# A change to a kernel

A Trainium2 kernel in Tile. Each change is traced through the code before it is run; then its result is given, and at the end why.

## The inputs

From the reference program:

~~~python
D_MODEL = 1024
BATCH = 1
SEQ = 512
DEPTH = 1
PLE_DIM = 256
ATTN_HEADS = 8
ATTN_KV_HEADS = 2
ATTN_HEAD_DIM = 64
ATTN_GROUPS = ATTN_HEADS // ATTN_KV_HEADS
WINDOW = 128
ATTN_BLOCK = 128
ROPE_THETA = 10000.0
DN_HEADS = 4
DN_HEAD_DIM = 128
DN_CONV = 4
DN_CHUNK = 64
D_FF = 4 * D_MODEL
EPS = 1e-6
ATTN_Q = ATTN_HEADS * ATTN_HEAD_DIM
ATTN_KV = ATTN_KV_HEADS * ATTN_HEAD_DIM
DN_W = DN_HEADS * DN_HEAD_DIM
MIX_WIDTH = ATTN_Q + DN_W
SPLIT_SIZES = (ATTN_Q, ATTN_KV, ATTN_KV, DN_W, DN_W, DN_W, DN_W, DN_HEADS, DN_HEADS)
D_IN = sum(SPLIT_SIZES)
CONV_CH = 3 * DN_W
RET_HEADS = 4
RET_DK = 128
RET_DV = 256
RET_CHUNK = 128
DIFF_HEADS = 4
DIFF_DK = 128
DIFF_DV = 256
Q_BLOCK = 128
N_GROUPS = 4
EXPERTS_PER_GROUP = 8
N_EXPERTS = 32
TOP_K = 2
D_EXPERT = 512
MOE_BLOCK = 128
RET_QK = 512
RET_V = 1024
DIFF_QK = 1024
DIFF_V = 1024
IN_OFFSETS = (512, 1024, 2048, 3072, 4096, 5120, 6144, 7168)
D_IN_2 = 8192
_drawn_inputs = setup_inputs
def setup_inputs(seed=0):
    out = dict(first_inputs(seed))
    for name, value in second_inputs(seed + 1).items():
        if name != "x":
            out[name + "_2"] = value
    return out
def setup_inputs(seed=0):
    import zlib
    import numpy as np
    out = dict(_drawn_inputs(seed))
    spreads = {}
    factors = {'sinks': 4.029,
     'norm_ple': 12.241,
     'lam_k2_2': 2.759,
     'diff_norm_2': 3.633,
     'b_router_expert_2': 3.697,
     'norm_final_2': 8.466,
     'b_router_group_2': 3.398}
    for name, (base, spread) in spreads.items():
        noise = np.random.default_rng([zlib.crc32(name.encode()), seed]).standard_normal(out[name].shape)
        drawn = base * np.exp(spread * noise) if base else spread * noise
        out[name] = __import__('jax').numpy.asarray(drawn.astype(out[name].dtype))
    for name, factor in factors.items():
        out[name] = (out[name] * factor).astype(out[name].dtype)
    return out
~~~

## The kernel

This version passes the check below. Parts that the changes do not touch are left out, as marked.

~~~python
from contextlib import ExitStack
import numpy as np
import concourse.bass as bass
import concourse.tile as tile
from concourse import mybir
from concourse._compat import with_exitstack
F32 = mybir.dt.float32
F32R = mybir.dt.float32r
I32 = mybir.dt.int32
AF = mybir.ActivationFunctionType
ALU = mybir.AluOpType
AX = mybir.AxisListType
PSUM = bass.MemoryType.PSUM
P = 128
S = 512
NT = S // P
D = 1024
KT = D // P
# ... lines 19 to 25 stand in the diff
WARM = (12, 14, 5)
THEN = 0
SILU = 1
ORDER = (0, 1, 2, 3, 4, 5)
STEPS = (0, 1, 2, 3, 4, 5, "r01", 6, 7, "s0", "s1", "r23", "s2", "s3")
BYPOOL = (0, 2)
# ... lines 32 to 52 stand in the diff
        if runs and k == runs[-1][0] + runs[-1][2] and m[k] == runs[-1][1] + runs[-1][2]:
            runs[-1][2] += 1
        else:
            runs.append([k, m[k], 1])
# ... lines 57 to 68 left out
_CONSTS1 = [("madd", 128), ("lev", 7 * 128), ("utri", 128), ("sel_last", 128), ("mask_s", 256)]
_CONSTSR = [("cos1", 512)]
_CONSTSS = [("sin1", 512)]
# ... lines 72 to 78 stand in the diff
        off[k] = (n, w)
        n += w
    return off, n
_GROUPS = {"c0": _CONSTS0, "c1": _CONSTS1, "cr": _CONSTSR, "cs": _CONSTSS, "c3": _CONSTS3, "c4": _CONSTS4, "c5": _CONSTS5, "c2": _CONSTS2}
_COFF = {g: _offsets(spec) for g, spec in _GROUPS.items()}
_CGRP = {k: g for g, spec in _GROUPS.items() for k, _ in spec}
def _const_tables():
    f32 = np.float32
    p = np.arange(P)[:, None]
    x = np.arange(P)[None, :]
    t = {}
    t["ident"] = (p == x).astype(f32)
    t["madd"] = np.where(p <= x, 0.0, NEG).astype(f32)
    lev = []
    for i in range(7):
        s = 1 << i
        lev.append(((x // (2 * s) == p // (2 * s)) & ((x // s) % 2 == 1) & ((p // s) % 2 == 0)).astype(f32))
    t["lev"] = np.concatenate(lev, 1)
    t["utri"] = (p <= x).astype(f32)
    t["sel_last"] = np.broadcast_to((p == P - 1), (P, P)).astype(f32)
    half = 32
    inv = (f32(1.0) / (f32(10000.0) ** (np.arange(half, dtype=f32) * f32(2.0 / 64)))).astype(f32)
    ang = (np.arange(S, dtype=f32)[None, :] * inv[np.arange(P) % half][:, None]).astype(f32)
    sgn = np.where((np.arange(P) % 64) < half, -1.0, 1.0)[:, None]
    t["cos1"] = np.cos(ang.astype(np.float64)).astype(f32)
    t["sin1"] = (np.sin(ang.astype(np.float64)) * sgn).astype(f32)
    xw = np.arange(256)[None, :]
    t["mask_s"] = np.where((xw > p) & (xw <= p + P), 0.0, NEG).astype(f32)
    xd = np.arange(512)[None, :]
    t["mask_d"] = np.where(xd <= 384 + p, 0.0, NEG).astype(f32)
    gamma = (1.0 - np.exp2(-5.0 - np.arange(4))).astype(f32).astype(np.float64)
    rel = (xd - p).astype(np.float64)
    t["ret"] = np.concatenate(
        [np.where(rel >= 0, np.exp(np.log(g) * np.maximum(rel, 0.0)), 0.0) * (128.0 ** -0.5) for g in gamma],
        1).astype(f32)
    inv2 = (f32(10000.0) ** (-np.arange(0, 128, 2, dtype=f32) / f32(128))).astype(f32)
# ... lines 115 to 122 stand in the diff
    u["iota_g"] = np.broadcast_to(np.arange(4, dtype=f32)[None] - f32(NE // 8), (P, 4))
    u["iota_s"] = np.broadcast_to(np.arange(P, dtype=f32)[None], (P, P))
# ... lines 125 to 134 stand in the diff
    k, n = w.shape
    return np.ascontiguousarray(w.reshape(k // P, P, n // P, P).transpose(1, 2, 0, 3)).reshape(P, -1)
def _col(v):
    return v.reshape(-1, P).T
def _bc(v):
    v = np.asarray(v).reshape(1, -1)
    return np.broadcast_to(v, (P, v.shape[1]))
def _pack(I):
    A = {}
    I = {k: np.asarray(v) for k, v in I.items()}
    A["xT"] = np.ascontiguousarray(I["x"][0].T.reshape(KT, P, S).transpose(1, 0, 2)).reshape(P, -1)
    A["pT"] = np.ascontiguousarray(I["p"][0, 0].T.reshape(2, P, S).transpose(1, 0, 2)).reshape(P, -1)
    w = I["w_in"][0]
    aq, ak, av, dq, dk, dv, dz, db, da = np.split(w, np.cumsum([512, 128, 128, 512, 512, 512, 512, 4, 4])[:-1], axis=1)
    order = [0, 4, 1, 5, 2, 6, 3, 7]
    aq = aq.reshape(D, 8, 64)[:, order].reshape(D, 512)
    dba = np.concatenate([db, da, np.zeros((D, 120), w.dtype)], 1)
    A["w_in"] = _wt(np.concatenate([dba, av, dk, dq, dv, ak, aq, dz], 1))
    wo = I["w_o"][0]
    wo = np.concatenate([wo[:512].reshape(8, 64, D)[order].reshape(512, D), wo[512:]], 0)
    A["w_o"] = np.concatenate([_wt(wo[:512]), _wt(wo[512:])], 1)
# ... lines 156 to 166 left out
    parts = []
# ... lines 168 to 226 left out
    for _ in main:
        i += 1
        for _ in range(n * i // steps - n * (i - 1) // steps):
            next(fill, None)
    for _ in fill:
        pass
class K:
# ... lines 234 to 238 left out
        self.ps = ctx.enter_context(tc.tile_pool(name="ps", bufs=4, space=PSUM))
        self.right = ctx.enter_context(ExitStack())
        self.wp = self.right.enter_context(self.pool("wp", "right"))
        self.hp = self.right.enter_context(self.pool("hp", "right"))
    def pool(self, name, side=None):
        return self.tc.tile_pool(name=name, bufs=1, side=side, reuse_waits="tile")
    def acc(self, name="acc"):
        return self.ps.tile([P, 512], F32, name=name, tag="acc", bufs=3)
    def pt(self, name="pt"):
        return self.ps.tile([P, 512], F32, name=name, tag="pt", bufs=5)
# ... lines 249 to 251 left out
    def c(self, name, a=0, b=None):
        g = _CGRP[name]
        o, w = _COFF[g][0][name]
        return self.ct[g][:, o + a:o + (w if b is None else b)]
# ... lines 256 to 258 left out
    def split(self, hi, lo, src, scale=None):
# ... lines 260 to 268 left out
    def wload(self, name, i):
        raw = self.wp.tile([P, 1024], F32, name="wraw", bufs=2)
# ... lines 271 to 273 left out
        hi = self.wp.tile([P, 1024], F32R, name="whi", bufs=3)
        lo = self.wp.tile([P, 1024], F32R, name="wlo", bufs=3)
# ... lines 276 to 279 left out
    def mm3(self, ps, w, uh, ul, off=0, start=True, stop=True):
# ... lines 281 to 283 left out
        for k in range(n):
            ws = slice(off + k * P, off + (k + 1) * P)
# ... lines 286 to 288 left out
    def led(self, w, uh, ul, at, fin, ps=None):
        ps = self.acc() if ps is None else ps
# ... lines 291 to 297 left out
    def rsqrt(self, pool, src, m, scale, name):
# ... lines 299 to 307 left out
        for _ in range(3):
            nc.vector.scalar_tensor_tensor(t, o, -0.5, o, op0=ALU.mult, op1=ALU.mult)
            nc.vector.tensor_mul(t, t, ms)
            last = nc.vector.scalar_tensor_tensor(o, t, 1.5, o, op0=ALU.add, op1=ALU.mult)
# ... lines 312 to 316 left out
    def rowbc(self, ps, col, n=NT):
# ... lines 318 to 323 left out
        ps = self.pt("keep")
        for _ in range(n):
            self.nc.tensor.matmul(ps[:, :P], self.ones, self.c("ident"), start=True, stop=True)
    def transposes(self, ps, srcs, ident=None):
# ... lines 328 to 331 left out
        self.ws = {0: self.wload("w_in", 0)}
# ... lines 333 to 335 left out
        self.ws[10] = self.wload("w_in", 10)
# ... lines 337 to 370 left out
    def wide(self, name):
        return self.r8.tile([P, 2048], F32, name=name, tag="r8", bufs=8)
    def norm_begin(self, gname, ap, nb=6, between=None, both=False):
# ... lines 374 to 397 left out
        def finish():
# ... lines 399 to 404 left out
            last = nc.scalar.activation(rb, pb, AF.Copy)
# ... lines 406 to 408 left out
    def mixer1(self):
        nc, tc, T = self.nc, self.tc, self.T
        with ExitStack() as es:
# ... lines 412 to 417 left out
            ws = {0: self.wsplit(self.ws[0])}
# ... lines 419 to 443 left out
            G = self.gates(ap, gb)
# ... lines 445 to 524 left out
            held = []
            for n in range(KT):
# ... lines 527 to 531 left out
                if n < NPART:
                    part = [avT, *aq][n]
# ... lines 534 to 585 left out
        be = ap.tile([P, 16], F32, name="begc")
# ... lines 587 to 606 left out
    def delta(self, ap, kT, qT, vb, G, oT):
        nc = self.nc
        H = 4
# ... lines 610 to 617 left out
        def each(ps, f):
            for h in range(H):
                a, b = f(h)
                last = nc.tensor.matmul(ps[:, h * P:(h + 1) * P], a, b, start=True, stop=True)
            return last.ins
        def prep(c):
            sl = slice(c * P, (c + 1) * P)
            col = lambda n: G[n][:, c * 4:(c + 1) * 4]
# ... lines 626 to 653 left out
            nc.vector.tensor_mul(kb, r4(pk2), bch(col("be")))
# ... lines 655 to 736 left out
    def delta_out(self, ap, oT, z, dh, dl, tmp):
        nc = self.nc
        H = 4
# ... lines 740 to 747 left out
    def sliding(self, ap, akT, aqT, avT, tmp):
# ... lines 749 to 754 left out
        col = lambda n: ap.tile([P, 4], F32, name=n, bufs=2)
# ... lines 756 to 799 left out
    def mlp(self, pp):
        nc, tc, T = self.nc, self.tc, self.T
        with ExitStack() as es:
# ... lines 803 to 811 left out
            def ada_(j):
                raw = ap.tile([P, 2 * D], F32, name="adaw", bufs=2)
# ... lines 814 to 819 left out
            for c in range(4):
                ah, al = [], []
                def up(ps):
                    t = ap.tile([P, S], F32, name="relu", tag="tmp", bufs=6)
                    last = nc.vector.scalar_tensor_tensor(t, ps, 0.0, rb, op0=ALU.max, op1=ALU.mult)
                    rooted[:] = [getattr(last, "ins", last)]
                    nc.scalar.activation(t, t, AF.Square)
                    h = ap.tile([P, S], F32R, name="ah", tag="act", bufs=20)
                    l = ap.tile([P, S], F32R, name="al", tag="act", bufs=20)
                    self.split(h, l, t)
                    ah.append(h)
                    al.append(l)
# ... lines 832 to 853 left out
                for n in range(KT):
                    ps = self.acc()
                    self.mm3(ps, self.wtile("w_down", c * KT + n), ah, al)
                    last = nc.vector.tensor_add(self.hT[n], self.hT[n], ps)
# ... lines 858 to 864 left out
    def ple(self):
        nc, tc, T = self.nc, self.tc, self.T
        with ExitStack() as es:
            ap = es.enter_context(self.pool("ple"))
            ph, pl = [[t[:, k * S:(k + 1) * S] for k in range(2)] for t in self.p2]
# ... lines 870 to 915 left out
            parts = [(st, self.ones[:, :1], slice(i, i + 1)) for i, st in enumerate((s1, s2))]
# ... lines 917 to 945 left out
            for k in range(KT):
# ... lines 947 to 952 left out
                last = nc.vector.scalar_tensor_tensor(ul[k], t, sh1[:, k:k + 1], uh[k].bitcast(F32), op0=ALU.add,
# ... lines 954 to 962 left out
    def rope_tables(self, ap):
        nc = self.nc
        if True:
# ... lines 966 to 974 left out
            rest = 2.0 * np.pi
            for _ in range(6):
                m, e = np.frexp(rest)
                part = float(np.ldexp(np.round(m * 256.0), int(e) - 8))
# ... lines 979 to 987 left out
    def mixer2(self):
        nc, tc, T = self.nc, self.tc, self.T
        uh, ul = self.u2
        H = 4
        scale = float(128.0 ** -0.5)
        with ExitStack() as es:
# ... lines 994 to 998 left out
            col = lambda n, m=4: ap.tile([P, m], F32, name=n, bufs=2)
# ... lines 1000 to 1015 left out
            def values(v):
                ws = [self.wtile("w_in2", pos[0] + i) for i in range(2)]
                pos[0] += 2
                for b in range(2):
                    ps = self.acc()
                    for j in range(2):
                        tok = slice((2 * b + j) * P, (2 * b + j + 1) * P)
# ... lines 1023 to 1079 left out
            def diff(q, k, v, oh, ol):
                aT = ap.tile([P, NT, S], F32, name="aT", tag="aT", bufs=1)
                held = {}
# ... lines 1083 to 1085 left out
                    s = [ap.tile([P, S], F32, name="ds", tag="ds", bufs=4) for _ in range(2)]
# ... lines 1087 to 1101 left out
                def turn(n):
                    nk = (n + 1) * P
                    s = held.pop(n)
                    pp = self.pt("pdt")
                    self.transposes(pp, [s[:, kt * P:(kt + 1) * P] for kt in range(n + 1)])
                    nc.scalar.activation(aT[:, 0:n + 1, n * P:(n + 1) * P],
                                         pp[:, :nk].rearrange("p (k q) -> p k q", q=P), AF.Copy)
# ... lines 1109 to 1180 left out
            dead = [ap.tile([P, S], F32, name="mo", tag=g, bufs=4) for g in ("ds", "oc") for _ in range(4)]
            dead += cut(ap.tile([P, NT, S], F32, name="mo", tag="aT", bufs=1).rearrange("p t s -> p (t s)"))
            for _ in range(2):
                dead += cut(ap.tile([P, NT, 256], F32, name="mo", tag="v", bufs=2).rearrange("p t d -> p (t d)"), 2)
# ... lines 1185 to 1189 left out
            for n in range(KT):
# ... lines 1191 to 1196 left out
                nc.vector.scalar_tensor_tensor(self.hT[n], ps, g1[:, n:n + 1], self.hT[n], op0=ALU.mult, op1=ALU.add)
            for k in range(KT):
                self.dbg(f"x1_{k}", self.hT[k])
    def moe(self):
        nc, tc, T = self.nc, self.tc, self.T
        with ExitStack() as es:
            mo = self.mo = es.enter_context(self.pool("mo"))
            with ExitStack() as sc:
                rp = sc.enter_context(self.pool("route", "right"))
                self.scraps = [[t, 0] for t in (self.cs, self.sn)]
                self.scraps += [[self.wp.tile([P, 1024], F32, name="scrap", tag=g, bufs=n), 0]
# ... lines 1208 to 1213 left out
                self.rows()
                self.x1_rows(1)
                with ExitStack() as self.late:
                    self.tables(rp, self.route(rp))
# ... lines 1218 to 1229 stand in the diff
                    nc.scalar.activation(self.g2[:, b * 512:(b + 1) * 512], pg, AF.Copy)
                    h = slice(b * HALF, (b + 1) * HALF)
                    nc.vector.tensor_copy(self.g2h[h], self.g2[h, b * 512:(b + 1) * 512])
                self.experts()
    def eload(self, src):
        raw = self.wide("eraw") if self.nraw % (8 + NMORE) < 8 else self.spare()
        self.nraw += 1
        last = self.nc.sync.dma_start(raw, src)
        self.loaded = getattr(last, "ins", last)
        return raw
    def spare(self):
        return self.extra.tile([P, 2048], F32, name="spare", bufs=NMORE)
    def scrap(self, ap, shape, name, dt=F32):
        m = int(np.prod(shape))
        for x in self.scraps:
            if x[1] + m <= x[0].shape[1]:
                t = x[0][:, x[1]:x[1] + m]
                x[1] += m
                if len(shape) > 1:
                    names = [f"x{i}" for i in range(len(shape))]
                    t = t.rearrange(f"p ({' '.join(names)}) -> p {' '.join(names)}",
                                    **dict(zip(names[1:], shape[1:])))
# ... lines 1252 to 1257 left out
    def u_slot(self, name):
        return self.hp.tile([P, S], F32, name=name, tag="u", bufs=16)
    def router_begin(self):
        nc = self.nc
        sh2 = self.mod[:, 3 * KT:4 * KT]
# ... lines 1263 to 1271 left out
        self.sh2 = sh2
# ... lines 1273 to 1295 left out
        ps = self.pt("ps_ss")
# ... lines 1297 to 1305 left out
    def route(self, ap):
        nc = self.nc
        V = nc.vector
# ... lines 1309 to 1312 left out
        b3 = lambda x, m: x.unsqueeze(2).to_broadcast([P, x.shape[1], m])
        gl = self.lg[:, :, 0:4]
        gm, gs, ge = t(NT), t(NT), t(NT, 4)
        V.tensor_reduce(gm, gl, axis=AX.X, op=ALU.max)
        eq, gi = t(NT, 4), t(NT)
        io = self.c("iota_g").unsqueeze(1).to_broadcast([P, NT, 4])
        V.tensor_tensor(eq, gl, b3(gm, 4), op=ALU.is_equal)
        V.tensor_mul(eq, eq, io)
        V.tensor_reduce(gi, eq, axis=AX.X, op=ALU.min)
        V.tensor_tensor(eq, eq, b3(gi, 4), op=ALU.is_equal)
# ... lines 1323 to 1336 left out
        V.tensor_tensor(oh, ioe, ea, op=ALU.is_equal)
        V.tensor_tensor(lt, ioe, ea, op=ALU.is_gt)
# ... lines 1339 to 1352 left out
        with self.tc.issue_after(ends.ins):
            self.keep(WARM[0])
        pm = t(NT, 2, NE)
        V.tensor_mul(pm, oh4, pr[:, :NT * NE].rearrange("p (t e) -> p t e", t=NT).unsqueeze(2)
                     .to_broadcast([P, NT, 2, NE]))
        V.tensor_reduce(lt[:, :, 0], pm.rearrange("p t k e -> p (t k) e"), axis=AX.X, op=ALU.add)
        dest = ap.tile([P, 2 * NT], I32, name="dest")
        V.tensor_copy(dest, lt[:, :, 0])
        ab = ap.tile([P, 2, 2 * NT], I32, name="ab")
# ... lines 1362 to 1369 stand in the diff
        V.tensor_tensor(ob, self.c("iota_e", 0, 8).unsqueeze(1).to_broadcast([P, 2 * NT, 8]), b3(ab[:, 0, :], 8),
# ... lines 1371 to 1381 stand in the diff
        last = V.tensor_copy(self.slot, pt[:, 0:8])
        self.late.enter_context(self.tc.issue_after(getattr(last, "ins", last)))
# ... lines 1384 to 1386 left out
        def weigh():
            gt = gs
            V.tensor_sub(ge, gl, b3(gm, 4))
# ... lines 1390 to 1394 left out
            last = nc.scalar.activation(w[:, :, 1:2], w[:, :, 1:2], AF.Exp)
            if SILU:
                with self.tc.issue_after(last.ins):
                    nc.scalar.activation(self.mo.tile([P, 1], F32, name="warm2"), self.ones[:, 0:1], AF.Silu)
            V.tensor_scalar_add(w[:, :, 0:1], w[:, :, 1:2], 1.0)
            V.reciprocal(w[:, :, 0:1], w[:, :, 0:1])
            V.tensor_mul(w[:, :, 0:1], w[:, :, 0:1], gt.unsqueeze(2))
            V.tensor_mul(w[:, :, 1:2], w[:, :, 1:2], w[:, :, 0:1])
            sw = self.mo.tile([P, 8, 2], I32, name="sw")
            wk, wr, ow = self.wk, t(2 * NT), self.ow
# ... lines 1405 to 1408 left out
                    V.tensor_sub(wr, wr if k else wf, wk[:, k, :].bitcast(F32))
            V.tensor_mul(ow, ob.unsqueeze(2).to_broadcast([P, 2 * NT, 3, 8]),
# ... lines 1411 to 1417 stand in the diff
            nc.sync.dma_start(self.tab.rearrange("(b p) c -> p b c", p=P), sw)
        return weigh
    def rows(self):
        nc = self.nc
        for t in range(NT):
            row = self.wp.tile([P, D], F32, name="h2row", tag="whi" if t % 2 else "wlo", bufs=3)
            for b in range(2):
                pp = self.acc("ph2")
                half = row[:, b * 512:(b + 1) * 512]
                self.transposes(pp, [self.xg[4 * b + k][:, t * P:(t + 1) * P] for k in range(4)])
                nc.scalar.activation(half, pp, AF.Identity, scale=self.r_ffn[:, t:t + 1])
            self.dbg(f"hr_{t}", row)
            nc.sync.dma_start(self.h2d[t * P:(t + 1) * P, :], row)
    def x1_rows(self, b):
        nc = self.nc
        for t in range(NT):
            pp = self.acc("px1")
            self.transposes(pp, [self.hT[4 * b + k][:, t * P:(t + 1) * P] for k in range(4)])
            x = self.u_slot("x1row")
            nc.scalar.activation(x, pp, AF.Copy)
            self.rowed = nc.sync.dma_start(self.x1d[t * P:(t + 1) * P, b * 512:(b + 1) * 512], x).ins
    def tables(self, ap, then):
        nc = self.nc
        V = nc.vector
        n = [0]
        def t(*shape, dt=F32):
            n[0] += 1
            return self.scrap(ap, shape, f"tb{n[0]}", dt)
        io = self.c("iota_e")
        cn = t(NE)
        V.tensor_sub(cn, self.se[:, NE:2 * NE], self.se[:, 0:NE])
        if not THEN:
            then()
# ... lines 1451 to 1457 stand in the diff
                V.scalar_tensor_tensor(key, key, top[:, i + 7:i + 8], key, op0=ALU.is_lt, op1=ALU.mult)
        ti = t(NE, dt=I32)
# ... lines 1460 to 1466 stand in the diff
        pm = t(NE)
        sp, cp = t(NE), t(NE)
        V.tensor_scalar(pm, en, ip, None, op0=ALU.is_equal)
        po = self.pt("porder")
        for i in range(2):
            last = nc.tensor.matmul(po[:, i * NE:(i + 1) * NE], self.se[0:NE, 64 + i:65 + i].to_broadcast([NE, P]), pm[0:NE],
                                    start=True, stop=True)
        if THEN:
            with self.tc.issue_after(last.ins):
                then()
        if WARM[2]:
            with self.tc.issue_after(last.ins):
# ... lines 1479 to 1481 left out
        win, left, off = t(NBLK, NE), t(NBLK, NE), t(NBLK, NE)
        b4 = lambda x: x.unsqueeze(1).to_broadcast([P, NBLK, NE])
        woff, wrow = [self.c(n).rearrange("p (b e) -> p b e", b=NBLK) for n in ("woff", "wrow")]
        V.tensor_sub(left, b4(cp), woff)
        V.tensor_tensor(off, left, wrow, op=ALU.is_le)
        V.tensor_add(win, b4(sp), woff)
        V.tensor_scalar(win, win, 2.0 * S, None, op0=ALU.min)
        V.scalar_tensor_tensor(off, off, BIG, wrow, op0=ALU.mult, op1=ALU.add)
        self.ix = self.mo.tile([P, NBLK * NE], I32, name="ix")
        V.tensor_add(self.ix.rearrange("p (b e) -> p b e", b=NBLK), win, off)
        self.iota_s = self.w_rt[:, :P]
# ... lines 1493 to 1512 stand in the diff
        nc.gpsimd.memset(t, int(BIG))
        nc.gpsimd.indirect_dma_start(
            out=t, out_offset=None, in_=self.tab[:, :], in_offset=bass.IndirectOffsetOnAxis(ap=ix, axis=0),
            bounds_check=2 * S - 1, oob_is_err=False)
# ... lines 1517 to 1528 stand in the diff
        r = slice(i % 2 * HALF, (i % 2 + 1) * HALF)
# ... lines 1530 to 1540 stand in the diff
                bounds_check=S - 1, oob_is_err=False)
            for h in range(2):
                k = slice(4 * h, 4 * h + 4)
                pp = self.pt("pxs")
# ... lines 1545 to 1593 stand in the diff
        m, r = (HALF, slice(HALF, P)) if few else (P, slice(0, P))
        pa = self.pt("paT")
        for k in range(4):
            nc.tensor.transpose(pa[:, k * P:k * P + m], s[:, k * P:(k + 1) * P], self.c("ident")[r, r])
# ... lines 1598 to 1621 stand in the diff
                    nc.vector.tensor_mul(y, ps[0], self.g2h)
                else:
                    for b in range(2):
                        cs = slice(b * 512, (b + 1) * 512)
                        nc.vector.tensor_mul(y[:, cs], ps[b], self.g2[:, cs])
            if stay:
                return y
            self.scatter(few, y, ix)
    def scatter(self, few, y, ix):
        self.nscat += 1
# ... lines 1632 to 1640 stand in the diff
                                   skip_runtime_bounds_check_because=why)
    def weights(self, e, c):
        return self.T["w_exp"][bass.ds(e, 1), :, c, :].rearrange("a p x -> p (a x)")
# ... lines 1644 to 1650 stand in the diff
            return self.weights(number[j], c)
        order = [(0, c) for c in range(4)] + [(1, c) for c in range(4)]
# ... lines 1653 to 1656 left out
        at = {u: i for i, u in enumerate(order)}
        pos = len(self.raws)
        assert list(self.raws) == order[:pos]
        def fetch(n):
            nonlocal pos
            while pos < min(n, len(order)):
                self.raws[order[pos]] = self.eload(source(*order[pos]))
                pos += 1
        def use(j, c):
            fetch(at[j, c] + 8 + NMORE)
            return self.raws.pop((j, c))
        return use, fetch
# ... lines 1669 to 1732 stand in the diff
                    i = step
                    if i not in parts:
                        parts[i] = self.pt("pl")
                        self.place(BIDE, rest[BIDE], parts[i], i)
                    self.place(NE - 1, rest[NE - 1], parts[i], i)
                    a = self.xf[i // 2][:, i % 2 * 512:(i % 2 + 1) * 512]
                    nc.vector.tensor_add(a, a, parts[i])
                    self.square(i)
                elif step[0] == "r":
                    self.roots([int(c) for c in step[1:]])
# ... lines 1743 to 1778 stand in the diff
            with (self.tc.issue_after(last) if last else ExitStack()):
                last = nc.sync.dma_start((xf, yf)[a][t], (self.x1d, self.yd)[a][t * P:(t + 1) * P, :])
                last = getattr(last, "ins", last)
        nc.sync.dma_start(self.nf[:, :D], self.T["rows"])
# ... lines 1783 to 1785 left out
        self.f = {n: self.post.tile([P, NT], F32, name="fin_" + n, bufs=1) for n in "qhwr"}
        self.f["s"] = [self.post.tile([P, NT], F32, name="fin_s", bufs=2) for _ in range(2)]
    def square(self, i):
        cs = slice(i % 2 * 512, (i % 2 + 1) * 512)
        self.nc.scalar.activation(self.nf[:, D:][:, cs], self.xf[i // 2][:, cs], AF.Square,
                                  accum_out=self.f["s"][i % 2][:, i // 2:i // 2 + 1])
    def roots(self, tiles):
# ... lines 1793 to 1795 left out
        for i in cols:
            nc.vector.tensor_scalar(q[:, i], self.f["s"][0][:, i], self.f["s"][1][:, i], 1.0 / D, op0=ALU.add, op1=ALU.mult)
        for i in cols:
            nc.vector.tensor_scalar(h[:, i], q[:, i], -0.5, -0.5 * EPS, op0=ALU.mult, op1=ALU.add)
# ... lines 1800 to 1802 left out
        for _ in range(3):
# ... lines 1804 to 1833 left out
~~~

## The check

Each version is built for the chip and then run in the instruction-level simulator with its race detector on. The run must end, and the outputs must be finite and agree with the reference within bounds. A version can fail by a data race, a semaphore race, a deadlock, NaN or inf, wrong values, a read of memory that it has not written, or a refusal by the build. The simulator fills memory that was never written with NaN and refuses most reads of bytes that still belong to an earlier tile. Tile gives a tile its slot at its first write; tiles of one tag take their slots in the order in which the code first writes them, while other ready work may be reordered; a deadlock over slots is found when the kernel is built. The race detector takes semaphore waits and drains, with what follows from them, as order. Queue order serves between TensorE's matmuls and transposes, except in the row-tile case below; on another engine it does not order a compute instruction's write after an earlier compute instruction's read, whatever the distance. It also counts as data races, when nothing orders them, two engines on one PSUM bank and 32-partition quadrant, reads included; two matmuls from different row tiles of one tiling mode into one bank and quadrant; and two Pool instructions in which different Q7 cores both read or both write the same 16 partitions, the cores being counted from each operand's start partition. A wait on an engine's compute instruction covers its earlier compute instructions. Most reads of SBUF or PSUM bytes last written under another tensor's name are refused, padding included.

## Change 1, to the kernel above

~~~diff
--- before.py
+++ after.py
@@ -19,7 +19,7 @@
 EPS = 1e-6
 NEG = -1e30
 NE = 32
-NMORE = 6
+NMORE = 8
 BIDE = NE - 2
 LEAD = (KT, 2, 1)
 HP = 60
@@ -32,21 +32,21 @@
 LOADS = [(1, 0), (1, 1), (0, 0), (0, 1), (1, 2), (0, 2), (1, 3), (0, 3)]
 XDVE = ()
 DE = 512
-AHEAD = 2
+AHEAD = 3
 NPART = 6
 NSCAN = 2
 KEEP = (1, 15, 8, 0)
-NBLK = S // P
+NBLK = 5
 BIG = 4096.0
+NX = (NBLK - 1) * NE
 HALF = P // 2
-WIDE = 7
-SECOND = (6, 11)
-_SMALL = iter(range(WIDE, NE - 2))
-RANK = {6: 0, 11: 1}
-RANK.update({j: j - 13 for j in range(15, 20)})
-RANK.update({j: next(_SMALL) for j in range(2, NE) if j not in RANK})
-FEW = [j >= 2 and RANK[j] >= WIDE for j in range(NE)]
-CAP = [HALF if FEW[j] else P for j in range(NE)]
+NFIX = 3
+PLAN = "HHHHHHHEHHHHHHHDHHHHHHHFHFHHHFHH"
+WIN = [{"H": (HALF,), "F": (P,), "E": (P, HALF), "D": (P, P)}[k] for k in PLAN]
+SECOND = [j for j in range(NE) if len(WIN[j]) > 1]
+_BY = sorted(range(NFIX, NE), key=lambda j: ("DEFH".index(PLAN[j]), j))
+RANK = {j: i for i, j in enumerate(_BY)}
+FEW = [WIN[j] == (HALF,) for j in range(NE)]
 def _runs(m):
     runs = []
     for k in sorted(m):
@@ -72,7 +72,7 @@
 _CONSTS3 = [("mask_d", 512), ("ret", 4 * 512)]
 _CONSTS4 = [("freq", 1), ("rsign", 1), ("side", 1)]
 _CONSTS2 = [("strict", 128), ("iota_g", 4), ("iota_s", 128), ("tok", 8)]
-_CONSTS5 = [("iota_x", 96), ("iota_e", 32), ("iota_f", 32), ("iota_p", 1), ("woff", 128), ("wrow", 128)]
+_CONSTS5 = [("iota_x", NX), ("iota_e", 32), ("iota_f", 32), ("iota_p", 1), ("woff", NBLK * NE), ("wrow", NBLK * NE)]
 def _offsets(spec):
     off, n = {}, 0
     for k, w in spec:
@@ -115,8 +115,8 @@
     t["freq"] = inv2[np.arange(P) % 64][:, None]
     t["rsign"] = np.where(np.arange(P) < 64, -1.0, 1.0).astype(f32)[:, None]
     u = t
-    u["iota_x"] = np.broadcast_to(1024.0 - np.arange(96, dtype=f32)[None], (P, 96)).copy()
-    u["iota_x"][:, list(SECOND)] = 0
+    u["iota_x"] = np.broadcast_to(1024.0 - np.arange(NX, dtype=f32)[None], (P, NX)).copy()
+    u["iota_x"][:, SECOND] = 0
     u["iota_e"] = np.broadcast_to(np.arange(NE, dtype=f32)[None], (P, NE))
     u["iota_f"] = u["iota_e"] - f32(NE)
     u["strict"] = (p < x).astype(f32)
@@ -125,10 +125,12 @@
     u["tok"] = (np.arange(P)[:, None] + P * (np.arange(8)[None] // 2)).astype(f32)
     u["iota_p"] = np.arange(P, dtype=f32)[:, None]
     u["side"] = (np.arange(P) >= HALF).astype(f32)[:, None]
-    few = np.array(FEW, f32)
-    u["woff"] = np.broadcast_to(np.concatenate([b * P - (b > 0) * HALF * few for b in range(NBLK)])[None], (P, NBLK * NE))
-    row = np.broadcast_to(np.arange(P, dtype=f32)[:, None], (P, NE))
-    u["wrow"] = np.concatenate([np.where(few > 0, row % HALF, row)] + [row] * (NBLK - 1), 1)
+    size = np.full((NBLK, NE), P, f32)
+    for j, w in enumerate(WIN):
+        size[:len(w), j] = w
+    u["woff"] = np.broadcast_to((np.cumsum(size, 0) - size).reshape(1, -1), (P, NBLK * NE))
+    row = np.arange(P, dtype=f32)[:, None]
+    u["wrow"] = np.where(size.reshape(1, -1) < P, row % HALF, row)
     return {g: np.ascontiguousarray(np.concatenate([t[k].reshape(P, -1) for k, _ in spec], 1), f32)
             for g, spec in _GROUPS.items()}
 def _wt(w):
@@ -1218,12 +1220,17 @@
             self.right.close()
             with ExitStack() as rs:
                 self.extra = rs.enter_context(self.pool("extra"))
+                self.rowp = rs.enter_context(self.pool("rowp", "right"))
                 self.post = rs.enter_context(self.pool("post", "right"))
+                self.xs = self.post.tile([P, KT, 9 * P], F32, name="xs")
                 self.g2 = self.post.tile([P, D], F32, name="g2row")
                 self.g2h = self.post.tile([P, 512], F32, name="g2half")
                 self.use, fetch = self.places()
+                rows = [self.spare() for _ in range(2)]
+                with self.tc.issue_after(self.rowed):
+                    fetch(6 + NMORE)
+                self.sorted_x(rows)
                 fetch(8 + NMORE)
-                self.sorted_x()
                 for b in range(2):
                     pg = self.pt("pg2")
                     self.rowbc(pg, self.mod[:, 5 * KT + 4 * b:5 * KT + 4 * b + 4], 4)
@@ -1362,8 +1369,9 @@
         V.tensor_scalar(ab[:, 0, :], dest, 7, None, op0=ALU.logical_shift_right)
         V.tensor_scalar(ab[:, 1, :], dest, 127, None, op0=ALU.bitwise_and)
         ob = t(2 * NT, 8)
-        hot, osr = [self.wp.tile([P, 1024], F32R, name="hot", tag=g, bufs=3) for g in ("whi", "wlo")]
-        osr = osr.rearrange("p (a m) -> p a m", a=2 * NT)
+        hot, *osr = [self.u_slot("hot").bitcast(F32R) for _ in range(3)]
+        four = osr
+        osr = [x.rearrange("p (a m) -> p a m", a=NT)[:, i] for x in osr for i in range(NT)]
         obr = hot[:, :64].rearrange("p (a m) -> p a m", a=2 * NT)
         self.ow = hot[:, 64:256].rearrange("p (a k m) -> p a k m", a=2 * NT, k=3)
         self.wk = hot[:, 256:280].rearrange("p (k a) -> p k a", k=3)
@@ -1371,11 +1379,11 @@
                         op=ALU.is_equal)
         V.tensor_mul(obr, ob, b3(self.c("tok"), 8))
         for a in range(0, 2 * NT, 4):
-            V.tensor_tensor(osr[:, a:a + 4], self.c("iota_s").unsqueeze(1).to_broadcast([P, 4, P]), b3(ab[:, 1, a:a + 4], P),
+            V.tensor_tensor(four[a // 4].rearrange("p (a m) -> p a m", a=4), self.c("iota_s").unsqueeze(1).to_broadcast([P, 4, P]), b3(ab[:, 1, a:a + 4], P),
                             op=ALU.is_equal)
         pt = self.pt("pslot")
         for a in range(2 * NT):
-            put = nc.tensor.matmul(pt[:, 0:8], osr[:, a, :], obr[:, a, :], start=(a == 0), stop=(a == 2 * NT - 1))
+            put = nc.tensor.matmul(pt[:, 0:8], osr[a], obr[:, a, :], start=(a == 0), stop=(a == 2 * NT - 1))
         with self.tc.issue_after(put.ins):
             self.keep(WARM[1])
         self.slot = self.mo.tile([P, 8], I32, name="slot")
@@ -1411,7 +1419,7 @@
                          wk.bitcast(F32).rearrange("p k a -> p a k").unsqueeze(3).to_broadcast([P, 2 * NT, 3, 8]))
             pw = self.pt("pwts")
             for a in range(2 * NT):
-                nc.tensor.matmul(pw[:, 0:24], osr[:, a, :], ow[:, a].rearrange("p k b -> p (k b)"), start=(a == 0),
+                nc.tensor.matmul(pw[:, 0:24], osr[a], ow[:, a].rearrange("p k b -> p (k b)"), start=(a == 0),
                                  stop=(a == 2 * NT - 1))
             V.tensor_copy(sw[:, :, 0], self.slot)
             V.tensor_reduce(sw[:, :, 1].bitcast(F32), pw[:, 0:24].rearrange("p (k b) -> p b k", k=3), axis=AX.X, op=ALU.add)
@@ -1451,7 +1459,7 @@
         key, top, m = t(NE), t(NE), t(NE)
         V.tensor_scalar(m, io, -1.0, float(NE), op0=ALU.mult, op1=ALU.add)
         V.scalar_tensor_tensor(key, cn, 2.0 * NE, m, op0=ALU.mult, op1=ALU.add)
-        V.memset(key[:, 0:2], -1.0)
+        V.memset(key[:, 0:NFIX], -1.0)
         for i in range(0, NE, 8):
             V.max(top[:, i:i + 8], key)
             if i + 8 < NE:
@@ -1460,7 +1468,7 @@
         V.tensor_copy(ti, top)
         V.tensor_scalar(ti, ti, 2 * NE - 1, None, op0=ALU.bitwise_and)
         en = t(NE)
-        V.tensor_copy(en[:, 0:2], io[:, 0:2])
+        V.tensor_copy(en[:, 0:NFIX], io[:, 0:NFIX])
         for p0, r0, n_ in _runs(RANK):
             V.tensor_scalar(en[:, p0:p0 + n_], ti[:, r0:r0 + n_], -1.0, float(NE), op0=ALU.mult, op1=ALU.add)
         ip = self.c("iota_p")
@@ -1493,20 +1501,22 @@
         nc.gpsimd.tensor_copy(self.iota_s, self.c("iota_s"))
         self.wtab = self.mo.tile([1, NBLK * NE], I32, name="wtab")
         self.etab = self.mo.tile([1, NBLK * NE], I32, name="etab")
-        self.xtab = self.mo.tile([1, 9], I32, name="xtab")
+        self.xtab = self.mo.tile([1, 17], I32, name="xtab")
         row = lambda x: x[0:1].rearrange("p b e -> p (b e)")
         V.tensor_copy(self.etab.rearrange("p (b e) -> p b e", b=NBLK), en[0:1].unsqueeze(1).to_broadcast([1, NBLK, NE]))
         V.tensor_copy(self.wtab, row(win))
-        self.fx = self.mo.tile([1, 96], F32, name="fx")
+        self.fx = self.mo.tile([1, NX], F32, name="fx")
         V.scalar_tensor_tensor(self.fx, row(left)[:, NE:], 0.0, self.c("iota_x")[0:1, :], op0=ALU.is_gt, op1=ALU.mult)
     def left_over(self):
         V = self.nc.vector
-        nx, vx = [self.mo.tile([1, n], F32, name=f"left{n}") for n in (1, 8)]
-        V.max(vx, self.fx)
-        V.tensor_scalar(self.xtab[:, 0:8], vx, -1.0, 1024.0, op0=ALU.mult, op1=ALU.add)
+        nx, vx = [self.mo.tile([1, n], F32, name=f"left{n}") for n in (1, 16)]
+        V.max(vx[:, 0:8], self.fx)
+        V.scalar_tensor_tensor(self.fx, self.fx, vx[:, 7:8], self.fx, op0=ALU.is_lt, op1=ALU.mult)
+        V.max(vx[:, 8:16], self.fx)
+        V.tensor_scalar(self.xtab[:, 0:16], vx, -1.0, 1024.0, op0=ALU.mult, op1=ALU.add)
         V.tensor_scalar(vx, vx, 0.0, None, op0=ALU.is_gt)
         V.tensor_reduce(nx, vx, axis=AX.X, op=ALU.add)
-        V.tensor_copy(self.xtab[:, 8:9], nx)
+        V.tensor_copy(self.xtab[:, 16:17], nx)
     def note(self, ix):
         nc = self.nc
         t = self.post.tile([P, 2], I32, name="note", bufs=NE + len(SECOND))
@@ -1517,12 +1527,11 @@
         return t
     def select(self, j):
         tok = self.tok[j]
-        self.sel[j] = self.post.tile([P, S], F32R, name="sel", bufs=2)
         for t in range(NT):
             self.nc.vector.tensor_scalar(self.sel[j][:, t * P:(t + 1) * P], self.iota_s, float(t * P), tok, op0=ALU.add,
                                          op1=ALU.is_equal)
-    def part(self, y):
-        t = self.post.tile([P, D], F32R, name="part", bufs=2)
+    def part(self, j, y):
+        t = self.parts[j]
         self.split(t[:, :512], t[:, 512:], y)
         return t[:, :512], t[:, 512:]
     def place(self, j, rows, ps, i):
@@ -1530,11 +1539,12 @@
         w = self.sel[j][r, i // 2 * P:(i // 2 + 1) * P]
         for k, x in enumerate(rows):
             self.nc.tensor.matmul(ps, w, x[r], start=(j == BIDE and k == 0), stop=(j == NE - 1 and k == 1))
-    def sorted_x(self):
-        nc = self.nc
-        self.xs = self.post.tile([P, KT, 9 * P], F32, name="xs")
-        for b in range(8):
-            row = self.post.tile([P, D], F32, name="row", tag=("ey", "part", "ex")[b % 3], bufs=2)
+    def sorted_x(self, more):
+        nc = self.nc
+        nc.vector.memset(self.xs[:, :, 2 * S:], 0.0)
+        rows = [self.rowp.tile([P, D], F32, name="row", tag=t, bufs=2) for t in ("ey", "ey", "ex", "ex")]
+        rows += [x[:, i * D:(i + 1) * D] for x in more for i in range(2)]
+        for b, row in enumerate(rows):
             last = nc.gpsimd.indirect_dma_start(
                 out=row, out_offset=None, in_=self.h2d[:, :],
                 in_offset=bass.IndirectOffsetOnAxis(ap=self.slot[:, b:b + 1], axis=0),
@@ -1545,49 +1555,48 @@
                 self.transposes(pp, [row[:, i * P:(i + 1) * P] for i in range(4 * h, 4 * h + 4)])
                 dst = self.xs[:, k, b * P:(b + 1) * P]
                 src = pp.rearrange("p (k s) -> p k s", k=4)
-                shift = self.sh2[:, k].unsqueeze(2).to_broadcast([P, 4, P])
-                if h and b:
-                    nc.scalar.activation(dst, src, AF.Copy)
-                    nc.gpsimd.tensor_add(dst, dst, shift)
+                if h:
+                    for i in range(4):
+                        nc.scalar.activation(dst[:, i], src[:, i], AF.Identity, bias=self.sh2[:, 4 + i:5 + i])
                 else:
-                    nc.vector.tensor_add(dst, src, shift)
+                    nc.vector.tensor_add(dst, src, self.sh2[:, k].unsqueeze(2).to_broadcast([P, 4, P]))
         self.gathered = last.ins
-        with self.tc.issue_after(last.ins):
-            nc.gpsimd.memset(self.xs[:, :, 2 * S:], 0.0)
     def window(self, col, m):
-        x = self.post.tile([P, KT, P], F32, name="ex", bufs=2)[:, :, :m]
+        x = self.rowp.tile([P, KT, P], F32, name="ex", bufs=2)[:, :, :m]
         self.nc.scalar.activation(x, self.xs[:, :, bass.ds(col, m)], AF.Copy)
         return x
     def halves(self, ps, lhs, rhs, start, stop):
         for i in range(2):
             self.nc.tensor.matmul(ps[i * HALF:(i + 1) * HALF], lhs, rhs[i], start=start, stop=stop)
-    def up_begin(self, j, few, xs):
-        if few:
+    def up_begin(self, xs):
+        out = []
+        for x in xs:
+            few = x.shape[-1] == HALF
             ps = self.acc("ph")
-            return [(ps, ps, x) for x in xs]
-        return [(self.acc("ph"), self.pt("pu"), x) for x in xs]
-    def up(self, few, pss, c, raw):
+            out.append((few, ps, ps if few else self.pt("pu"), x))
+        return out
+    def up(self, pss, c, raw):
         for q in range(2):
             k = 2 * c + q
             w = [raw[:, (2 * q + i) * 512:(2 * q + i + 1) * 512] for i in range(2)]
             st = dict(start=(k == 0), stop=(k == KT - 1))
-            for g, u, x in pss:
+            for few, g, u, x in pss:
                 if few:
                     self.halves(g, x[:, k, :], w, **st)
                 else:
                     for ps, y in ((g, w[0]), (u, w[1])):
                         self.nc.tensor.matmul(ps, x[:, k, :], y, **st)
-    def gated(self, few, pss, ws):
+    def gated(self, pss, ws):
         nc = self.nc
         out = []
         with self.tc.high_priority(offset=HP):
-            for (g, u, _), w in zip(pss, ws):
+            for (few, g, u, _), w in zip(pss, ws):
                 s = self.post.tile([P, 512], F32, name="es", bufs=3)
                 if few:
                     s, g, u, w = s[HALF:], g[:HALF], u[HALF:], w[HALF:]
                 nc.scalar.activation(s, g, AF.Silu)
                 nc.vector.scalar_tensor_tensor(s, s, w, u, op0=ALU.mult, op1=ALU.mult)
-                out.append(s)
+                out.append((few, s))
         return out
     def turn(self, few, s):
         nc = self.nc
@@ -1598,24 +1607,24 @@
         a = self.post.tile([P, 4, P], F32, name="ea", bufs=3)[:, :, :m]
         with self.tc.high_priority(offset=HP):
             nc.scalar.activation(a, pa.rearrange("p (k s) -> p k s", k=4)[:, :, :m], AF.Copy)
-        return a
-    def down(self, few, aa, use, ixs, stay=False):
-        nc = self.nc
-        pss = [[self.pt("py") for _ in range(1 if few else 2)] for _ in aa]
+        return few, a
+    def down(self, aa, use, ixs, stay=False):
+        nc = self.nc
+        pss = [[self.pt("py") for _ in range(1 if few else 2)] for few, _ in aa]
         for c in range(2):
             raw = use(4 + c)
             for q in range(2):
                 k = 2 * c + q
                 w = [raw[:, (2 * q + b) * 512:(2 * q + b + 1) * 512] for b in range(2)]
                 st = dict(start=(k == 0), stop=(k == 3))
-                for a, ps in zip(aa, pss):
+                for (few, a), ps in zip(aa, pss):
                     if few:
                         self.halves(ps[0], a[:, k, :], w, **st)
                     else:
                         for p, y in zip(ps, w):
                             nc.tensor.matmul(p, a[:, k, :], y, **st)
-        for ps, ix in zip(pss, ixs):
-            y = self.post.tile([P, D], F32, name="ey", bufs=2)
+        for (few, _), ps, ix in zip(aa, pss, ixs):
+            y = self.rowp.tile([P, D], F32, name="ey", bufs=2)
             with self.tc.high_priority(offset=HP):
                 if few:
                     y = y[:, :512]
@@ -1632,9 +1641,9 @@
         to = (self.x1d, self.yd)[self.nscat % 2]
         if few:
             to = to.rearrange("s (b x) -> (s b) x", b=2)
-        self.nc.gpsimd.indirect_dma_start(
+        self.scattered = self.nc.gpsimd.indirect_dma_start(
             out=to[:, :], out_offset=bass.IndirectOffsetOnAxis(ap=ix, axis=0), in_=y, in_offset=None,
-            bounds_check=(2 * S if few else S) - 1, oob_is_err=False, compute_op=ALU.add)
+            bounds_check=(2 * S if few else S) - 1, oob_is_err=False, compute_op=ALU.add).ins
     def load(self, ap, hi, *engines):
         why = "rows' places and experts' numbers, computed from one-hot counts that bound them"
         return self.nc.values_load(ap, engines=engines, min_val=0, max_val=hi,
@@ -1644,7 +1653,7 @@
     def places(self):
         number = {}
         def source(j, c):
-            if j < 2:
+            if j < NFIX:
                 return self.T["w_exp"][j, :, c, :]
             if j not in number:
                 number[j] = self.load(self.etab[0:1, j:j + 1], NE - 1, mybir.EngineType.SP)
@@ -1669,64 +1678,70 @@
     def experts(self):
         nc, tc, T = self.nc, self.tc, self.T
         ET = mybir.EngineType
-        notes, self.sel, self.tok, self.idx = {}, {}, {}, {}
-        windows = lambda j: [b * NE + j for b in range(2 if j in SECOND else 1)]
+        notes, self.tok, self.idx = {}, {}, {}
+        windows = lambda j: [(b * NE + j, m) for b, m in enumerate(WIN[j])]
         def look(j):
-            t = [self.note(self.ix[:, i:i + 1]) for i in windows(j)]
-            ws = [x[:, 1:2].bitcast(F32) for x in t]
-            ixs = [x[:, 0:1] for x in t]
-            if FEW[j]:
-                i2 = self.post.tile([P, 1], I32, name="note2", bufs=NE)
-                nc.vector.tensor_scalar(i2, ixs[0], 2.0, self.c("side"), op0=ALU.mult, op1=ALU.add)
-                if j >= BIDE:
-                    self.idx[j] = i2
-                    self.tok[j] = self.mo.tile([P, 1], F32, name=f"tok{j}")
-                    nc.vector.tensor_copy(self.tok[j], ixs[0])
-                ixs = [i2]
-            notes[j] = ws, ixs
+            notes[j] = [], []
+            for i, m in windows(j):
+                t = self.note(self.ix[:, i:i + 1])
+                ix = t[:, 0:1]
+                if m == HALF:
+                    i2 = self.post.tile([P, 1], I32, name="note2", bufs=NE)
+                    nc.vector.tensor_scalar(i2, ix, 2.0, self.c("side"), op0=ALU.mult, op1=ALU.add)
+                    if j >= BIDE:
+                        self.idx[j] = i2
+                        self.tok[j] = self.mo.tile([P, 1], F32, name=f"tok{j}")
+                        nc.vector.tensor_copy(self.tok[j], ix)
+                    ix = i2
+                notes[j][0].append(t[:, 1:2].bitcast(F32))
+                notes[j][1].append(ix)
         held = {}
         def turn(j):
-            held[j] = [self.turn(FEW[j], s) for s in held[j]]
+            held[j] = [self.turn(*s) for s in held[j]]
         def down(j):
-            r = self.down(FEW[j], held.pop(j), lambda c: self.use(j, c), notes.pop(j)[1], j >= BIDE)
+            r = self.down(held.pop(j), lambda c: self.use(j, c), notes.pop(j)[1], j >= BIDE)
             if j >= BIDE:
                 rest[j] = r
         rest = {}
-        with tc.issue_after(self.gathered):
+        behind = self.gathered
+        with tc.issue_after(behind):
             for j in range(AHEAD):
                 look(j)
         for j in range(NE):
             if j == 0:
-                xs = [self.xs[:, :, 0:P]]
+                xs = [self.xs[:, :, 0:HALF]]
             else:
-                xs = [self.window(self.load(self.wtab[0:1, i:i + 1], 2 * S, ET.Activation), CAP[j]) for i in windows(j)]
-            if j + AHEAD < NE:
-                look(j + AHEAD)
-            few = FEW[j]
-            pss = self.up_begin(j, few, xs)
+                xs = [self.window(self.load(self.wtab[0:1, i:i + 1], 2 * S, ET.Activation), m) for i, m in windows(j)]
+            pss = self.up_begin(xs)
             last = j - 1 if j - 1 in held else None
             for c in range(4):
                 if c == 2 and last is not None and j != 1:
                     turn(last)
                     down(last)
-                self.up(few, pss, c, self.use(j, c))
-            held[j] = self.gated(few, pss, notes[j][0])
+                    behind = self.scattered
+                self.up(pss, c, self.use(j, c))
+            held[j] = self.gated(pss, notes[j][0])
             if j == 1:
                 for i in range(2):
                     turn(i)
                     down(i)
+                behind = self.scattered
+            if j + AHEAD < NE:
+                with tc.issue_after(behind):
+                    look(j + AHEAD)
+        self.closing()
         for j in range(BIDE, NE):
             self.select(j)
         with tc.issue_after(self.loaded):
             self.gather()
-        rest[BIDE] = self.part(rest[BIDE])
+        rest[BIDE] = self.part(BIDE, rest[BIDE])
         turn(NE - 1)
         down(NE - 1)
         parts = {}
         for i in ORDER:
             parts[i] = self.acc("pl") if len(parts) < 3 else self.pt("pl")
             self.place(BIDE, rest[BIDE], parts[i], i)
-        rest[NE - 1] = self.part(rest[NE - 1])
+        rest[NE - 1] = self.part(NE - 1, rest[NE - 1])
         with tc.manual_schedule(engines={ET.DVE, ET.PE}):
             for step in STEPS:
                 if isinstance(step, int):
@@ -1743,36 +1758,41 @@
                 else:
                     self.scaled(int(step[1]))
         self.left_over()
-        n = nc.values_load(self.xtab[0:1, 8:9], min_val=0, max_val=8)
+        n = nc.values_load(self.xtab[0:1, 16:17], min_val=0, max_val=16)
         with tc.If(n > 0):
             for j in range(BIDE, NE):
                 hi, lo = rest[j]
-                y = self.post.tile([P, D], F32, name="ey", bufs=2)[:, :512]
+                y = self.rowp.tile([P, D], F32, name="ey", bufs=2)[:, :512]
                 nc.vector.tensor_add(y, hi.bitcast(F32), lo.bitcast(F32))
                 self.scatter(True, y, self.idx[j])
             with tc.For_i(0, n, 1) as v:
-                c = nc.values_load(self.xtab[0:1, bass.ds(v, 1)], min_val=0, max_val=95)
+                c = nc.values_load(self.xtab[0:1, bass.ds(v, 1)], min_val=0, max_val=NX - 1)
                 e = nc.values_load(self.etab[0:1, bass.ds(c, 1)], min_val=0, max_val=NE - 1)
                 col = nc.values_load(self.wtab[0:1, NE:][:, bass.ds(c, 1)], min_val=0, max_val=2 * S)
                 ii = self.post.tile([P, 1], I32, name="ii")
                 nc.vector.tensor_copy(ii, self.ix[:, NE:][:, bass.ds(c, 1)])
                 note = self.note(ii)
                 once = lambda c_: self.eload(self.weights(e, c_))
-                pss = self.up_begin(None, False, [self.window(col, P)])
+                pss = self.up_begin([self.window(col, P)])
                 for c_ in range(4):
-                    self.up(False, pss, c_, once(c_))
-                s = self.gated(False, pss, [note[:, 1:2].bitcast(F32)])
-                self.down(False, [self.turn(False, s[0])], once, [note[:, 0:1]])
+                    self.up(pss, c_, once(c_))
+                s = self.gated(pss, [note[:, 1:2].bitcast(F32)])
+                self.down([self.turn(*s[0])], once, [note[:, 0:1]])
             self.gather()
             for i in range(2 * NT):
                 self.square(i)
             self.roots(range(NT))
             for t in range(NT):
                 self.scaled(t)
+    def closing(self):
+        self.sel, self.parts = {}, {}
+        for j in range(BIDE, NE):
+            x = self.wide("closing")
+            self.sel[j], self.parts[j] = x[:, :S].bitcast(F32R), x[:, S:S + D].bitcast(F32R)
     def gather(self):
         nc = self.nc
         self.nf = self.wide("nfrow")
-        x = [self.spare() for _ in range(NT)]
+        x = [self.wide("rowf") for _ in range(NT)]
         xf, yf = [[x[i + t // 2][:, t % 2 * D:(t % 2 + 1) * D] for t in range(NT)] for i in (0, NT // 2)]
         last = None
         for a, t in LOADS:
~~~

### Trace

1. Hunks in order.
- Constants: NMORE 6→8, AHEAD 2→3, NBLK 4→5, NX=128, NFIX=3; PLAN gives WIN, SECOND, RANK, FEW.
- `iota_x` 128 wide; `woff`, `wrow` 160 wide, built from `size`.
- `moe`: new pool `rowp`; `xs` allocated earlier; two `spare` tiles as rows; `fetch(14)`, `sorted_x`, `fetch(16)`.
- `route`: `hot` and `osr` move from whi/wlo to three tiles of tag `u`.
- `tables`, `left_over`: NFIX; `xtab` 17 wide; two rounds of `max`.
- `select`, `part`: views of `closing` tiles (tag r8).
- `sorted_x`: eight row buffers; VectorE memset; ScalarE bias.
- `window`, `up`, `gated`, `down`: `few` per window; ex/ey in `rowp`.
- `experts`: `look` moved behind the scatter; expert 0 takes 64 columns; `closing()`.
- `gather`: `rowf` tiles from r8 instead of `spare`.

2. Tables. PLAN by index: E at 7, D at 15, F at 23, 25 and 29, all others H. SECOND=[7,15]. `_BY` is 15, 7, 23, 25, 29, then 3, 4, ..., with ranks 0 to 28. The memset removes three keys, so 29 real keys fill ranks 0 to 28. Places 30 and 31 are H, as `place` needs. Offsets: an H place has sizes 64,128,128,128,128 and `woff` 0,64,192,320,448, covering 576 rows. E has sizes 128,64,128,128,128, `woff` 0,128,192,320,448, also 576 rows. Every count up to 512 is covered.

3. Indices. Leftover blocks 1 to 4 have 128 entries, equal to NX. `c` ≤127 reads `wtab[NE+c]` ≤159, inside 160. A leftover window always uses P rows. The only half-sized block above block 0 is (1,7), and `iota_x[:, SECOND]=0` removes it. `win` is clamped to 1024, and 1024+128 = 9·P, so `window` stays inside `xs`. Columns 1024 and up are zeroed by the memset, which is disjoint from the gathered columns. Expert 0 starts at sorted column 0, so `0:HALF` matches its 64-row window.

4. Leftover count. Places 0 and 1 and ranks 5 and 6 now hold only 64 rows, so more leftovers can arise. `fx` values 1024−c are distinct. `is_lt vx[7]` removes the first eight; if fewer than eight exist, `vx[7]`=0 and everything becomes 0. Capacity is 16. The mean load is 1024/32 = 32 rows. Even 16 experts just above 64 rows would use all 1024. That bound rules out an overflow.

5. PSUM for E (j=7). `up_begin` takes acc, pt, acc. With j=6 gated before, at most three acc are live out of 3, and the gated reader releases j=6's tile without needing j=7. At c==2, `turn(6)` takes a pt and `down(6)` a pt: three of 5 at most. During j=8, `down(7)` takes three pt after two `paT` tiles, each freed by its ScalarE copy. For D (j=15): 2 acc + 2 pt, plus turn and down of 14 gives four pt. During j=16 (one acc), `down(15)` holds four py; the fifth slot plus the freed `paT` slots suffice. TensorE writes py after both transposes in queue order, and the copies do not wait on py. No cycle.

6. Tags es, ea, ex, ey, note, note2. es (3): one from j=14 is released in `turn(14)` before two from j=15. ex (2): j=15 needs both; j=14's up matmuls finish earlier in code. j=16 waits for j=15's matmuls, and ScalarE's `gated(15)` precedes it in code. `note` has 34 slots for 34 windows. `note2` is used by 27 H places plus the E half, 28 ≤ 32. Rows in ey/ex are released by the transposes in `sorted_x`.

7. Spare slots during `sorted_x`. `eload` sends nraw%16<8 to r8 and the rest to `spare`. The initial value of `nraw` and the prefetched `raws` are left out. With eight prefetched in r8, `fetch(14)` takes six spares and the rows two: 8 of 8. The row tiles are created first but first written after the six loads, and they still find two free slots. `fetch(16)` takes two more, which wait on the rows; the rows' readers are the transposes, which depend on no weight. The suspicion of a slot cycle closes on the count 6+2=8.

8. Steady ring. `use` fetches to `at+16`: loads at..at+15 are live, 16 tiles in 8+8 slots. The newest load of a tag waits for the load 16 earlier, already consumed earlier in code. The rest of `order` is left out.

9. r8 at the end. 32 experts × 6 loads = 192, a multiple of 16; if `nraw` counts from 0 with the first expert load, loads 176–183 are r8 and 184–191 spare. `closing()` takes 2, `gather` takes nf and 4 `rowf`: 7 ≤ 8. The loads still pending for `down(31)` are then among the last, in spare. Even with one in r8 the total is 8. The gather DMAs are issued after `self.loaded`, so no weight load sits behind them on the sync queue.

10. Inside the If. `y` reads hi/lo, the last use of the closing tiles. The loop's `once` loads 192–197 go to r8, each consumed in turn. The first gather's tiles are last read by `scaled` before the If, since the second `gather` makes new tiles. The tail of `gather` that assigns `self.xf` is partly left out. The second gather needs five r8 slots, which are free by then.

11. `closing` views. `sel` covers columns 0:512, fully written by `select` over four t. `parts` covers 512:1536, hi and lo each written by `split` from a 512-wide y. Columns 1536 onward are never read. Writes and reads go under the one tile name, the writes in float32r views, so the matmul operands have float32r producers. Tile tracks both.

12. Tag `u`, 16 slots. Three more tiles are live until `weigh`. `xg` indexes eight tiles, last read in `rows()`, which precedes `route`. `x1row` tiles are released by their DMAs. Other holders are left out; the printed ones cannot exhaust 16. `four[a//4]` is 512 wide = 4×128, written whole before `osr[a]` is read. `hot` uses columns up to 280 of 512, each part written before its read.

13. New operands. The ScalarE Identity reads PSUM with an SBUF `[P,1]` bias `sh2[:,4+i]`, matching k=4+i; `rows` prints the same kind of pointer operand. h=0 goes to VectorE with one PSUM input from a different pt tile, hence a different bank while both are live. The GpSimd add and memset are removed, so no Pool compute touches `xs`. In `gated`, g and u of a few window share a bank on quadrants 0–1 and 2–3, and VectorE waits on ScalarE's s.

14. Ordering of `look`. `issue_after(behind)` places the Pool memset and gather after the scatter of j−1. The scatter needs y of j−1, which needs notes made four trips earlier. No cycle. At j=0, `behind` is the last row gather. Scatter-adds on `x1d` and `yd` stay under Tile's tracking of those tensors.

15. Space per partition. `extra` grows 16 KiB. The `sel` tag (4 KiB) and `part` tag (8 KiB) go; ex/ey (16 KiB) only move to `rowp`. The tables in `mo` add about 0.5 KiB. Net growth is about 4.5 KiB after `self.right.close()`. The other pools are left out, so the total cannot be formed.

16. Weighing. No printed line yields a certain fault. The open risks are SBUF space, a slot cycle through the unseen start of `nraw`, and the longer leftover path. The riskiest new access is the gather into two `spare` tiles amid weight prefetch, closed by `fetch(6 + NMORE)` leaving exactly two slots. The version is expected to pass.

Verdict before the run: it passes the check (chance of passing: 72 in 100).

### Result

The version passed the check.

## Why change 1 passed

A near version deadlocked:

~~~text
DeadlockException: Deadlock detected!
Tile spare_10687 (needed by I-10784, InstDMACopy from kernel.py::1547) is waiting for a slot of tag 'spare' (without tag= or offset=, a tile's tag is its name) of pool 'extra' (bufs=8); all of that tag's slots are held by spare_10689, spare_10691, spare_10693, spare_10695, spare_10697, spare_10699, spare_10701, spare_10703.
Tile eraw_10937 (needed by I-10938, InstDMACopy from kernel.py::1243) is waiting for a slot of tag 'r8' of pool 'r8' (bufs=8); all of that tag's slots are held by eraw_10109, eraw_10152, eraw_10195, eraw_10238, eraw_10897, eraw_10903, eraw_10909, eraw_10931.
[cut]
~~~

From that version to this one:

~~~diff
--- before.py
+++ after.py
@@ -1229,6 +1229,7 @@
                 rows = [self.spare() for _ in range(2)]
                 with self.tc.issue_after(self.rowed):
-                    fetch(8 + NMORE)
+                    fetch(6 + NMORE)
                 self.sorted_x(rows)
+                fetch(8 + NMORE)
                 for b in range(2):
                     pg = self.pt("pg2")
~~~

The tightest place is tag `spare` of pool `extra`, with `bufs=NMORE` = 8. The change borrows two of its tiles, `rows = [self.spare() for _ in range(2)]`, as gather buffers for `sorted_x`, while `eload` sends every load with `nraw % 16 >= 8` to the same tag. A tile gets its slot at its first write, a rule of the check. The two row tiles are first written by gathers inside `sorted_x`, after the prefetch in code.

With `fetch(6 + NMORE)`, loads 8 to 13 take six slots and the rows take two: 6+2 = 8. The later `fetch(8 + NMORE)` adds loads 14 and 15. Those wait for slots freed by the rows' transposes, which need no weights.

The near version called `fetch(8 + NMORE)` first, so loads 8 to 15 took all eight slots. The message shows this: `spare_10687`, needed by DMA I-10784, waits on `spare_10689` to `spare_10703`, eight holders numbered after it. It is a row tile: the DMA that needs it is at line 1547, not at `eload`'s line 1243, and the row gathers are the only other first writes of `spare` tiles. Loads 8 to 15 come after the eight up tiles of experts 0 and 1 in `order`, so their slots free only in down matmuls or in later experts' matmuls. The down matmuls need notes that `look` fetches behind the last row gather (`issue_after(behind)`), and the later experts need windows of `xs` that `sorted_x` must fill first. The r8 wait of `eraw_10937` likely follows from the same stall. The pass covers the simulator only; the chip was not run.

The trace in hindsight. Step 7 decided it, with 6+2=8. It assumed that `nraw` and the prefetched `raws` put the first spare load at load 8; eight spare holders in the near run agree.

Step 6 is incomplete in "`note` has 34 slots for 34 windows": that holds for the placed windows, but the loop's `self.note(ii)` adds a 35th tile, which reuses a released slot.

Step 10 names only the last reader, `scaled`: the adds of `place` results and `square` read them earlier, all before the If, so its conclusion holds. Step 14 does not hold for trip 1, where `behind` is the scatter of expert 1 itself, nor for the notes of experts 0 to 2, which are made before the loop; no cycle follows from either.

Steps 8, 9, 10, 12 and 15 rested on left-out lines. The result settles SBUF space and slot cycles at build. Whether the leftover loop ran is not shown.

To carry over. When a change borrows tiles from a tag that a prefetch also fills, count the tag's slots in order of first write, not of the `tile()` call, and, if the prefetched tiles free only behind work that needs the borrowed ones, check that the prefetch issued before those writes leaves slots free for the borrowed tiles.
